# A change to a kernel

A Trainium2 kernel in raw Bass. Each change is traced through the code before it is run; then its result is given, and at the end why.

## The inputs

From the reference program:

~~~python
D_MODEL = 1024
BATCH = 1
SEQ = 256
DEPTH = 1
D_CONV = D_MODEL // 2
CONV_WIDTH = 31
M_INNER = D_MODEL // 2
M_HEADS = 4
M_HEAD_DIM = M_INNER // M_HEADS
QK_CONV_WIDTH = 4
CHUNK = 64
N_GROUPS = 4
E_PER_GROUP = 8
N_EXPERTS = N_GROUPS * E_PER_GROUP
TOP_K = 2
D_EXPERT = D_MODEL // 2
EXPERT_ROWS = 128
RMS_EPS = 1e-6
LN_EPS = 1e-5
IN_WIDTHS = (D_CONV, D_CONV, M_INNER, M_INNER, M_INNER, M_INNER, M_HEADS, M_HEADS, D_MODEL, D_MODEL)
D_IN = 2 * D_CONV + 4 * M_INNER + 2 * M_HEADS + 2 * D_MODEL
DEPTH_2 = 2
N_MIXERS = 2
GRID_W = 64
Q_BLOCK = 128
EPS = 1e-6
A_HEAD_DIM = 64
A_N_HEADS = D_MODEL // (2 * A_HEAD_DIM)
A_ROT = A_HEAD_DIM // 4
ROPE_THETA_1D = 500000.0
B_HEAD_DIM = 128
B_N_HEADS = D_MODEL // B_HEAD_DIM
B_N_KV = max(1, B_N_HEADS // 4)
B_GROUP = B_N_HEADS // B_N_KV
ROPE_THETA_AXIAL = 10000.0
D_FF = -(-8 * D_MODEL // (3 * 256)) * 256
N_A_LAYERS = (DEPTH_2 + 1) // 2
N_B_LAYERS = DEPTH_2 // 2
_drawn_inputs = setup_inputs
def setup_inputs(seed=0):
    out = dict(first_inputs(seed))
    for name, value in second_inputs(seed + 1).items():
        if name != "x":
            out[name + "_2"] = value
    return out
def setup_inputs(seed=0):
    import zlib
    import numpy as np
    out = dict(_drawn_inputs(seed))
    spreads = {}
    factors = {'b_ada': 2.771,
     'g_norm1': 8.0,
     'conv_dw_b': 7.345,
     'conv_ln_g': 8.0,
     'conv_ln_b': 8.0,
     'qk_conv_b': 8.0,
     'm_norm_g': 8.0,
     'g_norm2': 4.695,
     'b_rg': 8.0,
     'b_re': 8.0,
     'g_final': 2.686,
     'ada_b_2': 3.516,
     'norm1_g_2': 8.0,
     'norm2_g_2': 7.205,
     'a_lam_k1_2': 3.836,
     'a_lam_q2_2': 64.0,
     'a_lam_k2_2': 200.0,
     'a_subln_g_2': 8.0,
     'b_qnorm_g_2': 8.0,
     'b_knorm_g_2': 8.0,
     'final_g_2': 7.167}
    for name, (base, spread) in spreads.items():
        noise = np.random.default_rng([zlib.crc32(name.encode()), seed]).standard_normal(out[name].shape)
        drawn = base * np.exp(spread * noise) if base else spread * noise
        out[name] = __import__('jax').numpy.asarray(drawn.astype(out[name].dtype))
    for name, factor in factors.items():
        out[name] = (out[name] * factor).astype(out[name].dtype)
    return out
~~~

## The kernel

This version passes the check below. Parts that the changes do not touch are left out, as marked.

~~~python
from contextlib import ExitStack
import concourse.bass as bass
from concourse import mybir
F32 = mybir.dt.float32
I32 = mybir.dt.int32
ALU = mybir.AluOpType
ACT = mybir.ActivationFunctionType
AX = mybir.AxisListType
P = 128
S = 256
TT = S // P
D = 1024
KC = D // P
DC = D // 2
CC = DC // P
NH = 4
CONV_W = 31
QK_W = 4
NG, EPG = 4, 8
# ... lines 20 to 25 stand in the diff
RMS_EPS = 1e-6
LN_EPS = 1e-5
A_HEADS, A_HD, A_ROT = 8, 64, 16
B_HEADS, B_KV, B_HD = 8, 2, 128
D_FF = 2816
FJ = D_FF // (2 * P)
LAM_INIT = 0.2
NS = 6
SLOT = 4096
# ... lines 35 to 43 stand in the diff
        for _ in range(pairs[j]):
            plan[f"ada{m}"] = g
            m += 1
            g += 2
    for name, n in (("conv_out", 1), ("m_out", 1), ("w_out", 2), ("moe", 3 * NBLK), ("a_qkv", 6), ("a_o", 2),
                    ("ffn0", 2 * FJ), ("b_qkv", 3), ("b_o", 2), ("ffn1", 2 * FJ)):
        plan[name] = g
        g += n
    plan["end"] = g
    return plan, pairs
# ... lines 54 to 71 left out
def build(nc, a, out):
    plan, pairs_after = stream_plan()
# ... lines 74 to 80 left out
    mod_dram = nc.dram_tensor("mod_rows", [3, 6, D], F32, kind="Internal").ap()
    with ExitStack() as ctx:
        def sb(name, shape, dt=F32):
            return ctx.enter_context(nc.sbuf_tensor(name, shape, dt))
        def sem(name):
            return ctx.enter_context(nc.semaphore(name))
        bank = [ctx.enter_context(nc.psum_tensor(f"bank{i}", [P, 512], F32)) for i in range(8)]
        acc = bank[0:4]
        tpb = bank[4:6]
# ... lines 90 to 92 left out
        x = sb("x", [P, TT, D])
        h = sb("h", [P, TT, D])
        hT = sb("hT", [P, KC, S])
        mod = sb("mod", [P, 6, D])
        gvec = sb("gvec", [P, D])
        arow = sb("arow", [P, 2, D])
        part = sb("part", [P, 2, 512])
        ident = sb("ident", [P, P])
        ones = sb("ones", [P, P])
        sel = sb("sel", [P, 1])
        before = sb("before", [P, P])
        cap = sb("cap", [P, S])
        iota = sb("iota", [P, 2, R])
        iota4 = sb("iota4", [P, NG])
        iota32 = sb("iota32", [P, NE])
# ... lines 108 to 113 stand in the diff
        col = sb("col", [P, CC, 45])
        csb = sb("csb", [P, 16, 32])
        subcol = sb("subcol", [P, 1])
# ... lines 117 to 122 left out
        bifs = sb("bif", [P, 2])
        bif = bifs[HP:HP + NH, :]
# ... lines 125 to 127 left out
        def view(n, *dims):
            v = phase[:, top[0]:top[0] + n]
            top[0] += n
            assert top[0] <= PHASE, top[0]
            if len(dims) == 2:
                return v.rearrange("p (a b) -> p a b", b=dims[1])
            if len(dims) == 3:
                return v.rearrange("p (a b c) -> p a b c", b=dims[1], c=dims[2])
            if len(dims) == 4:
                return v.rearrange("p (a b c d) -> p a b c d", b=dims[1], c=dims[2], d=dims[3])
            return v
        UP, QP = S + CONV_W - 1, S + QK_W - 1
        upad = view(CC * UP, CC, UP)
        uacc = view(CC * S, CC, S)
        cacc = view(CC * S, CC, S)
        qpad = view(CC * QP, CC, QP)
        kpad = view(CC * QP, CC, QP)
        vm = view(TT * NH * (P + 1), TT, NH, P + 1)
        hm = view(TT * DC, TT, DC)
# ... lines 147 to 149 left out
        wif = view(KC * 8, KC, 8)
        rmcol = view(16, 2, TT, NH)
# ... lines 152 to 157 stand in the diff
        sgb = mod[:, 3:5, :]
        so = mod[:, 5, :].rearrange("p (t n) -> p t n", t=TT)
# ... lines 160 to 203 left out
        tmp = part
        wc = part[:, :, :].rearrange("p b (t n) -> p b t n", t=TT)
        full = [sem(f"ring_full{i}") for i in range(NS)]
# ... lines 207 to 217 stand in the diff
        sq_done, rstd_done, h_done, x_done = (sem(n) for n in ("sq_done", "rstd_done", "h_done", "x_done"))
        tp_full, tp_free = sem("tp_full"), sem("tp_free")
        g_full = sem("gemm_full")
        g_free = {"act": sem("gemm_free_act"), "dve": sem("gemm_free_dve")}
        gates_full, gates_done, gr_ready = sem("gates_full"), sem("gates_done"), sem("gate_rows_ready")
        gx_done = sem("gate_exp_done")
        qk_conv, qk_silu = sem("qk_conv"), sem("qk_silu")
        u_ready, ud_ready, usq_ready, ln_sqrt, un_ready, ut_ready = (
            sem(n) for n in ("u_ready", "u_centred", "u_squared", "ln_sqrt", "u_normed", "uT_ready"))
        st_full, st_free = sem("st_full"), sem("st_free")
        arg_ready, e_ready, pt_ready = sem("arg_ready"), sem("e_ready"), sem("pt_ready")
        hm_c, hm_sq, hm_var, hm_rstd, hm_ready = (sem(n) for n in ("hm_centred", "hm_squared", "hm_var", "hm_rstd", "hm_ready"))
        merged = sem("merged")
        g_exp, m_ready, routed = sem("route_exp"), sem("m_ready"), sem("routed")
        ovf_ready = sem("ovf_ready")
        gu_full, silu_done, hh_done, tr_full, tr_done, y_full, y_done = (
            sem(n) for n in ("gu_full", "silu_done", "hh_done", "tr_full", "tr_done", "y_full", "y_done"))
        pw_ready, ga_full, ga_done, moe_full = (sem(n) for n in ("pw_ready", "ga_full", "ga_done", "moe_full"))
        rope_done, lam_ready, lam_exp = sem("rope_done"), sem("lam_ready"), sem("lam_exp")
        s_full, mx_done, e_done, w_done = (sem(n) for n in ("s_full", "mx_done", "e_done", "w_done"))
        pv_full, pv_read = sem("pv_full"), sem("pv_read")
        o_done, o_sq, o_var, o_rstd, o_ready = (sem(n) for n in ("o_done", "o_sq", "o_var", "o_rstd", "o_ready"))
        f_full, fs_done, f_done, facc_full = (sem(n) for n in ("f_full", "fs_done", "f_done", "facc_full"))
        out_done = sem("out_done")
        def wait_item(pe, g, i=None, per=0):
            v = 16 * (g // NS + 1)
            if i is not None:
                assert per % NS == 0
                v = v + i * (16 * per // NS)
# ... lines 247 to 252 stand in the diff
                pe.wait_ge(g_free[who], emptied[k - 4])
        def used_before(name):
            end = len(gplan) if name is None else gindex[(name, 0)]
            return sum(who == "dve" for _, _, who in gplan[:end])
        def bank_of(name, j):
            return acc[gindex[(name, j)] % 4]
        def filled(eng, name, j):
            eng.wait_ge(g_full, gindex[(name, j)] + 1)
        def read(eng, name, j):
            k = gindex[(name, j)]
            eng.wait_ge(g_free[gplan[k][2]], emptied[k])
        def wait_x(eng, version, t=TT - 1):
            if version == 0:
                eng.wait_ge(x_in, 16)
            else:
                eng.wait_ge(x_done, TT * (version - 1) + t + 1)
        block = ctx.enter_context(nc.Block())
        @block.sync
        def _(sp):
            def load(dst, src, g, i=None, per=0, sems=full):
                if i is None:
                    if g >= NS:
                        sp.wait_ge(ring_used, g - NS + 1)
                else:
                    sp.wait_ge(ring_used, i * per + (g - NS + 1))
# ... lines 278 to 306 stand in the diff
                load(slot(g, KC, 512), kxn(a["w_in"][0])[:, :, c0:c0 + 512], g)
                for _ in range(2 * pairs_after[j]):
                    ada(n)
                    n += 1
            g = plan["conv_out"]
            load(slot(g, 4, D), kxn(a["w_conv_out"][0]), g)
            g = plan["m_out"]
            load(slot(g, 4, D), kxn(a["w_m_out"][0]), g)
            for j in range(2):
                g = plan["w_out"] + j
                load(slot(g, KC, 512), kxn(a["w_out"][0])[:, :, j * 512:(j + 1) * 512], g)
# ... lines 318 to 327 left out
            sp.wait_ge(ovf_ready, 1)
# ... lines 329 to 333 left out
            with sp.Else():
                for s_ in range(NS):
                    g = max(z for z in range(plan["moe"] + 3 * MAIN) if z % NS == s_)
                    sp.wait_ge(full[s_], 16 * (g // NS + 1))
                    sp.sem_inc(full[s_], 16 * (3 * SPILL // NS))
                sp.sem_inc(ring_used, 3 * SPILL)
# ... lines 340 to 345 left out
            def ffn(l):
                wi = a["f_w_in_2"][l].rearrange("(c p) (u n) -> p c u n", p=P, u=2)
                wo = a["f_w_out_2"][l].rearrange("(j m p) n -> j p m n", p=P, m=2)
                base = plan[f"ffn{l}"]
                def gu(j, g, i=None):
                    s = ring[:, g % NS, :].rearrange("p (c u n) -> p c u n", u=2, n=2 * P)
                    load(s[:, :, 0, :], wi[:, :, 0, bass.ds(j * (2 * P), 2 * P)], g, i, 6, gate_full)
                    sp.dma_start(s[:, :, 1, :], wi[:, :, 1, bass.ds(j * (2 * P), 2 * P)]).then_inc(full[g % NS], 16)
# ... lines 354 to 358 left out
                with sp.Fori(0, (FJ - 2) // 3) as i:
                    for s in range(3):
                        gu(i * 3 + (2 + s), base + 3 + 2 * s, i)
                        dn(i * 3 + (1 + s), base + 4 + 2 * s, i)
                dn(FJ - 1, base + 2 * FJ - 1)
            ffn(0)
            for j in range(3):
                g = plan["b_qkv"] + j
                load(slot(g, KC, 512), kxn(a["b_w_qkv_2"][0])[:, :, j * 512:(j + 1) * 512], g)
            for j in range(2):
                g = plan["b_o"] + j
                load(slot(g, KC, 512), kxn(a["b_w_o_2"][0])[:, :, j * 512:(j + 1) * 512], g)
            ffn(1)
        @block.gpsimd
        def _(pool):
            steps = [0]
            def step(ins):
                ins.then_inc(pool_step, 1)
                steps[0] += 1
# ... lines 378 to 387 stand in the diff
            step(pool.memset(upad[:, :, 0:CONV_W - 1], 0.0))
            step(pool.memset(qpad[:, :, 0:QK_W - 1], 0.0))
# ... lines 390 to 405 stand in the diff
                           allow_small_or_imprecise_dtypes=True))
            step(pool.iota(iota32[:, :], pattern=[[1, NE]], base=0, channel_multiplier=0,
                           allow_small_or_imprecise_dtypes=True))
            step(pool.iota(iotab[:, :, :], pattern=[[1, SPILL], [0, NE]], base=0, channel_multiplier=0,
# ... lines 410 to 427 stand in the diff
                     a["final_g_2"].rearrange("(o d) -> o d", o=1)]
            def load_gain(n):
                if n == 3:
                    wait_x(pool, 3)
                elif n >= 1:
                    pool.wait_ge(g_used, n if n <= 2 else n - 1)
                pool.dma_start(gvec[:, :], gains[n].broadcast_to([P, D])).then_inc(g_in, 16)
            def root(n_out, src, tmp_, width, eps, done):
                step(pool.tensor_scalar(tmp_, src, 1.0 / width, eps, ALU.mult, ALU.add))
                settle()
                n = tmp_.shape[-1]
                pool.tensor_tensor(n_out, tmp_, half[:, 0:1].to_broadcast([P, n]), ALU.pow).then_inc(done, 1)
# ... lines 440 to 456 stand in the diff
            pool.wait_ge(merged, 1)
            for v in range(3, 6):
                load_mod(0, v)
# ... lines 460 to 462 left out
            pool.dma_start(rbias[:, 0:NG], a["b_rg"].broadcast_to([P, NG])).then_inc(wr_in, 16)
            pool.dma_start(rbias[:, NG:36], a["b_re"].broadcast_to([P, NE])).then_inc(wr_in, 16)
            for v in range(3):
                load_mod(1, v)
            pool.wait_ge(h_done, 4)
            load_gain(2)
            for v in range(3, 5):
                load_mod(1, v)
# ... lines 471 to 476 left out
            def block_rows(q, i):
# ... lines 478 to 486 left out
                pool.tensor_tensor(pos4, pos4, rows64[:, 0:1].to_broadcast([P, 2 * TT]), ALU.subtract).then_inc(block_step, 1)
# ... lines 488 to 524 left out
            for v, name in enumerate(("a_lam_q1_2", "a_lam_k1_2", "a_lam_q2_2", "a_lam_k2_2")):
                pool.dma_start(lamv[:, v, :], a[name].broadcast_to([P, A_HD])).then_inc(att_in, 16)
# ... lines 527 to 544 left out
            pool.dma_start(qkg[:, 0, :], a["b_qnorm_g_2"].broadcast_to([P, P])).then_inc(att_in, 16)
            pool.dma_start(qkg[:, 1, :], a["b_knorm_g_2"].broadcast_to([P, P])).then_inc(att_in, 16)
# ... lines 547 to 558 left out
        def _(pe):
# ... lines 560 to 564 left out
            def fill(srcs, idn=P):
                k = n_tp[0]
                if k >= 2:
                    pe.wait_ge(tp_free, k - 1)
                for j, (src, c0) in enumerate(srcs):
                    rows_, cols_ = src.shape[0], src.shape[-1]
                    last = pe.transpose(tpb[k % 2][0:cols_, c0:c0 + rows_], src, ident[0:rows_, 0:rows_])
                last.then_inc(tp_full, 1)
                n_tp[0] += 1
            def turned():
                pe.wait_ge(tp_free, n_tp[0])
            def output(name, j):
                k = n_g[0]
                assert gplan[k][0:2] == (name, j), (gplan[k], name, j)
# ... lines 579 to 588 stand in the diff
                    g = plan[f"ada{m}"] + w
                    wait_item(pe, g)
                    if n == 0:
                        pe.wait_ge(csb_ready, 1)
                    if n >= 2:
                        pe.wait_ge(part_sb, n - 1)
                    s = slot(g, KC, 512)
                    v = 0 if m < 6 else 8
                    for k in (0, 2, 4, 6, 1, 3, 5, 7):
                        q = k // 2
                        last = pe.matmul(sc[w][32 * q:32 * q + 32, :], csb[:, v + k, :], s[:, k, :],
                                         start=(k % 2 == 0), stop=(k % 2 == 1))
                        if k == 0:
                            pay(last)
# ... lines 603 to 618 stand in the diff
                    for u in range(2):
                        fill([(h[:, t, (4 * u + c) * P:(4 * u + c + 1) * P], c * P) for c in range(4)])
                turned()
# ... lines 622 to 632 left out
            def by_tokens(name, j, t, lhs, rhs, kc):
                o = output(name, j)
                for k in range(kc):
                    last = pe.matmul(o[:, :], lhs[:, k, t * P:(t + 1) * P], rhs[:, k, :],
                                     start=(k == 0), stop=(k == kc - 1))
                    if k == 0:
# ... lines 639 to 650 stand in the diff
                for k in range(KC):
                    last = pe.matmul(tpb[0][HP:HP + NH, z * S:(z + 1) * S], wif[:, k, 4 * z:4 * z + 4], hT[:, k, :],
# ... lines 653 to 659 stand in the diff
                wait_item(pe, g)
                for u in range(2):
                    if j < 4:
# ... lines 663 to 668 left out
                for _ in range(pairs_after[j]):
                    if held:
                        combine(held.pop(0))
                    partial(m)
# ... lines 673 to 685 left out
            pe.wait_ge(gr_ready, 1)
            pe.wait_ge(row_done, 36)
# ... lines 688 to 695 left out
            def scores(hd):
                if hd == 0:
                    pe.wait_ge(qk_silu, 2 * CC)
# ... lines 699 to 721 left out
            pe.wait_ge(ut_ready, CC)
# ... lines 723 to 763 left out
            pe.matmul(o[:, 2 * NE:3 * NE], ones[:, :], mm_[:, 1, :], start=False, stop=True).then_inc(g_full, 1)
# ... lines 765 to 855 left out
            for z in range(2):
                pe.wait_ge(rope_done, z + 1)
                for t in range(TT):
                    for u in range(2):
                        src = (qsb, ksb)[z]
# ... lines 861 to 911 left out
            def swiglu(l):
                base = plan[f"ffn{l}"]
# ... lines 914 to 947 left out
                down_(0, base + 2, 0, True).then_inc(ring_used, 1)
                with pe.Fori(0, (FJ - 2) // 3) as i:
                    for s_ in range(3):
                        gate_up(2 + s_, base + 3 + 2 * s_, i * 3 + (2 + s_), i=i)
                        down_((1 + s_) % 3, base + 4 + 2 * s_, i * 3 + (1 + s_), False, i).then_inc(ring_used, 1)
                down_((FJ - 1) % 3, base + 2 * FJ - 1, FJ - 1, False, stop=True).then_inc(facc_full, 1)
# ... lines 954 to 992 left out
        def _(act):
            n_tp, steps = [0], [0]
            def empty(fn):
                k = n_tp[0]
                act.wait_ge(tp_full, k + 1)
                fn(tpb[k % 2]).then_inc(tp_free, 1)
                n_tp[0] += 1
            def chunks(bank_):
                return bank_[:, :].rearrange("p (c n) -> p c n", c=4)
            def to_feature_major(dst):
                for t in range(TT):
                    for u in range(2):
                        empty(lambda b: act.copy(dst[:, 4 * u:4 * u + 4, t * P:(t + 1) * P], chunks(b)))
            def squares(n):
                for t in range(TT):
                    wait_x(act, n, t)
                    act.activation(h[:, t, :], x[:, t, :], ACT.Square, accum_out=stat[:, n, t:t + 1]).then_inc(sq_done, 1)
            def take(name, j, dst, src, func=ACT.Copy, scale=1.0):
                filled(act, name, j)
                act.activation(dst, src(bank_of(name, j)), func, scale=scale).then_inc(g_free["act"], 1)
            two = lambda b: b[:, :].rearrange("p (c n) -> p c n", c=2)
            whole = lambda b: b[:, :]
            def vectors(b):
# ... lines 1016 to 1023 stand in the diff
            act.wait_ge(act_step, 1)
            act.activation(grow[:, 2, :], grow[:, 2, :], ACT.Ln, bias=1.0).then_inc(gx_done, 1)
            for j in range(2):
                take("glu_b", j, cacc[:, 2 * j:2 * j + 2, :], two, ACT.Sigmoid)
            for name, pad in (("q", qpad), ("k", kpad)):
                for j in range(2):
# ... lines 1030 to 1047 stand in the diff
            act.activation(cacc[:, :, :], uacc[:, :, :], ACT.Square).then_inc(usq_ready, 1)
            filled(act, "lnvar", 0)
            act.activation(ln[:, 1, :], bank_of("lnvar", 0)[:, 0:S], ACT.Sqrt, bias=eps5[:, 0:1], scale=1.0 / DC)\
# ... lines 1051 to 1056 left out
            for hd in range(NH):
# ... lines 1058 to 1060 left out
            for c in range(CC):
                act.activation(uT[:, c, :], uacc[:, c, :], ACT.Silu, bias=col[:, c, 33:34], scale=col[:, c, 32:33])\
                   .then_inc(ut_ready, 1)
            act.wait_ge(hm_c, 1)
            act.activation(cacc[:, :, :], hm[:, :, :].rearrange("p t (a n) -> p (t a) n", a=2), ACT.Square).then_inc(hm_sq, 1)
# ... lines 1066 to 1079 left out
            def gathered(half_, b, n):
                act.wait_ge(ga_full, n)
                act.copy(xg[:, b, 4 * half_:4 * half_ + 4, :], chunks(tpb[0])).then_inc(ga_done, 1)
            gathered(0, 0, 1)
            gathered(1, 0, 2)
            def four_blocks(i):
                for q in range(BODY):
                    act.wait_ge(gu_full, i * BODY + (q + 1))
                    act.activation(sg, sc[0][:, 0:256], ACT.Silu).then_inc(silu_done, 1)
# ... lines 1089 to 1107 left out
            def a_exp(hd):
                act.wait_ge(mx_done, hd + 1)
                for c in range(2):
                    for t in range(TT):
                        j = 2 * c + t
                        act.activation(ex[:, hd % 2, c, t, :], score_banks[hd % 2][c][:, t * S:(t + 1) * S], ACT.Exp,
                                       bias=nmx[:, hd % 2, j:j + 1], accum_out=ssum[:, hd % 2, j:j + 1]).then_inc(e_done, 1)
# ... lines 1115 to 1129 left out
            def swiglu(l):
                def silu(m, v):
                    act.wait_ge(f_full, v)
                    act.activation(fs[:, m, :], sc[m][:, 0:S], ACT.Silu).then_inc(fs_done, 1)
# ... lines 1134 to 1153 left out
            def b_exp(hd):
                act.wait_ge(mx_done, A_HEADS + hd + 1)
                for t in range(TT):
                    act.activation(ex[:, hd % 2, 0, t, :], sc[hd % 2][:, t * S:(t + 1) * S], ACT.Exp,
                                   bias=nmx[:, hd % 2, t:t + 1], scale=B_HD ** -0.5,
# ... lines 1159 to 1174 left out
        def _(dve):
            steps = [0]
            def step(ins):
                ins.then_inc(dve_step, 1)
                steps[0] += 1
                return steps[0]
            def settle(n=None):
                dve.wait_ge(dve_step, steps[0] if n is None else n)
            def bc(ap, shape):
                return ap.to_broadcast(shape)
            def parts(m):
                for w in range(2):
                    n = 2 * m + w
# ... lines 1188 to 1210 stand in the diff
                    settle(s[t])
                    dve.tensor_tensor(h[:, t, :], h[:, t, :], mod[:, sh, :], ALU.add).then_inc(h_done, 1)
# ... lines 1213 to 1219 stand in the diff
            dve.wait_ge(gates_full, 1)
            dve.wait_ge(small_in, 48)
            li, lf, lt, ng, rr, mr = (grow[:, z, :] for z in range(6))
            step(dve.tensor_scalar(li, tpb[0][HP:HP + NH, 0:S], bif[:, 0:1], None, ALU.add))
# ... lines 1224 to 1245 stand in the diff
                    for c in range(CC):
                        w = col[:, c, col0 + stride * j:col0 + stride * j + 1]
                        src = pad[:, c, j:j + S]
                        if j == 0:
                            ins = dve.tensor_scalar(dst[:, c, :], src, w, col[:, c, bias_col:bias_col + 1], ALU.mult, ALU.add)
                        else:
                            settle(last_of[key, c])
                            ins = dve.scalar_tensor_tensor(dst[:, c, :], src, w, dst[:, c, :], ALU.mult, ALU.add)
# ... lines 1254 to 1257 left out
            def u_taps(j0, j1):
                taps(upad, uacc, j0, j1, CONV_W, 0, 1, 31, "u", u_ready)
            def q_conv(z):
                read(dve, ("q", "k")[z], 1)
                if z:
                    dve.wait_ge(qk_silu, CC)
                taps((qpad, kpad)[z], cacc, 0, QK_W, QK_W, 35 + z, 2, 43 + z, ("q", "k")[z], qk_conv)
            def glu():
                for j in range(2):
                    filled(dve, "glu_a", j)
                    read(dve, "glu_b", j)
                    two = bank_of("glu_a", j)[:, :].rearrange("p (c n) -> p c n", c=2)
                    dve.tensor_tensor(upad[:, 2 * j:2 * j + 2, CONV_W - 1:UP], two, cacc[:, 2 * j:2 * j + 2, :], ALU.mult)\
# ... lines 1271 to 1279 stand in the diff
                rows_(m)
            filled(dve, "lnsum", 0)
            dve.tensor_scalar(ln[:, 0, :], bank_of("lnsum", 0)[:, 0:S], 1.0 / DC, None, ALU.mult).then_inc(g_free["dve"], 1)
            read(dve, "lnsum", 0)
            dve.wait_ge(u_ready, CC)
            dve.tensor_tensor(uacc[:, :, :], uacc[:, :, :], bc(ln[:, 0:1, :], [P, CC, S]), ALU.subtract).then_inc(ud_ready, 1)
# ... lines 1286 to 1323 left out
            dve.tensor_tensor(uacc[:, :, :], uacc[:, :, :], bc(ln[:, 0:1, :], [P, CC, S]), ALU.mult).then_inc(un_ready, 1)
# ... lines 1325 to 1329 left out
            dve.tensor_tensor(hv, hv, bc(mst[:, 0:8].unsqueeze(2), [P, 8, P]), ALU.subtract).then_inc(hm_c, 1)
# ... lines 1331 to 1352 left out
            def residual(name, l):
                dve.wait_ge(mod_in[2], 16 * (l + 1))
# ... lines 1355 to 1364 left out
            def add_sums(l):
                dve.wait_ge(mod_in[5], 16 * (l + 1))
# ... lines 1367 to 1382 left out
            dve.tensor_tensor(lg, bank_of("route", 0)[:, 0:72].rearrange("p (t n) -> p t n", t=TT),
                              bc(rbias.unsqueeze(1), [P, TT, 36]), ALU.add).then_inc(g_free["dve"], 1)
# ... lines 1385 to 1390 left out
            dve.tensor_tensor(c(4, 4), gl, bc(c(16), [P, TT, NG]), ALU.subtract).then_inc(g_exp, 1)
# ... lines 1392 to 1415 left out
            dve.tensor_tensor(c(20), c(19), c(18), ALU.subtract).then_inc(g_exp, 1)
# ... lines 1417 to 1456 left out
            def four_blocks(i):
                for q in range(BODY):
# ... lines 1459 to 1461 left out
                    dve.tensor_copy(trs, tpb[1][:, :]).then_inc(tr_done, 1)
# ... lines 1463 to 1468 left out
            with dve.If(spilled > 0):
                with dve.Fori(MAIN // BODY, NBLK // BODY) as i:
# ... lines 1471 to 1477 stand in the diff
                dve.scalar_tensor_tensor(x[:, t, :], x[:, t, :], rstd[:, 2, t:t + 1], gvec[:, :], ALU.mult, ALU.mult)\
                   .then_inc(x_done, 1)
# ... lines 1480 to 1484 left out
            settle()
            dve.tensor_reduce(lam[:, 0:2], lamv[:, 0:3:2, :], AX.X, ALU.add).then_inc(lam_ready, 1)
            def rotate(x1, x2, cos, sin, t4, last=None):
# ... lines 1488 to 1491 left out
                settle()
# ... lines 1493 to 1547 left out
            dve.tensor_tensor(ov, ov, bc(hst[:, 32:48].unsqueeze(2), [P, 16, P]), ALU.mult).then_inc(o_ready, 1)
# ... lines 1549 to 1592 left out
            def b_take(hd):
                dve.wait_ge(pv_full, A_HEADS + hd + 1)
                dve.tensor_tensor(osb[:, :, hd * P:(hd + 1) * P],
                                  acc[hd % 2][:, 0:2 * P].rearrange("p (t n) -> p t n", t=TT),
                                  bc(rsum[:, hd % 2, 0:2].unsqueeze(2), [P, TT, P]), ALU.mult).then_inc(pv_read, 1)
# ... lines 1598 to 1605 left out
                if hd >= 1:
                    b_take(hd - 1)
            b_take(B_HEADS - 1)
# ... lines 1609 to 1615 stand in the diff
                dve.scalar_tensor_tensor(h[:, t, :], x[:, t, :], rstd[:, 7, t:t + 1], gvec[:, :], ALU.mult, ALU.mult)\
                   .then_inc(o_done, 1)
_INS = ["x", "c", "w_ada", "b_ada", "g_norm1", "w_in", "b_if", "conv_dw_w", "conv_dw_b", "conv_ln_g", "conv_ln_b",
        "w_conv_out", "qk_conv_w", "qk_conv_b", "m_norm_g", "w_m_out", "w_out", "g_norm2", "w_rg", "b_rg", "w_re",
        "b_re", "w_e_gate", "w_e_up", "w_e_down", "g_final", "c_2", "ada_w_2", "ada_b_2", "norm1_g_2", "norm2_g_2",
        "a_w_qkv_2", "a_w_o_2", "a_lam_q1_2", "a_lam_k1_2", "a_lam_q2_2", "a_lam_k2_2", "a_subln_g_2", "b_w_qkv_2",
# ... lines 1622 to 1648 left out
~~~

## The check

Each version is built for the chip and then run in the instruction-level simulator with its race detector on. The run must end, and the outputs must be finite and agree with the reference within bounds. A version can fail by a data race, a semaphore race, a deadlock, NaN or inf, wrong values, a read of memory that it has not written, or a refusal by the build. The simulator fills memory that was never written with NaN and refuses most reads of bytes that still belong to an earlier tile.

## Change 1, to the kernel above

~~~diff
--- before.py
+++ after.py
@@ -20,6 +20,7 @@
 NE = NG * EPG
 R = 64
 MAIN = NE
+FIRST = 2
 SPILL = 8
 NBLK = MAIN + SPILL
 BODY = 4
@@ -35,9 +36,10 @@
 PHASE = 10372
 BIG = 1e30
 def stream_plan():
-    pairs = [2, 2] + [1] * 8
-    plan = {f"ada{m}": 2 * m for m in range(6)}
-    m, g = 6, 12
+    pairs = [1, 1, 2, 2, 2, 2, 2, 2, 1, 1]
+    assert FIRST + sum(pairs) == 18
+    plan = {f"ada{m}": 2 * m for m in range(FIRST)}
+    m, g = FIRST, 2 * FIRST
     for j in range(10):
         plan[f"w_in{j}"] = g
         g += 1
@@ -108,6 +110,8 @@
         iotab = sb("iotab", [P, SPILL, NE])
         rows = hT[0:45, 0:2, :].rearrange("p a n -> p (a n)")
         rows2 = hT[0:17, 2, 0:P]
+        BP = 32
+        biases = arow[BP:BP + 18, 0, :]
         HP = 96
         grow = arow[HP:HP + NH, :, :].rearrange("p a n -> p (a n)")[:, 0:6 * S].rearrange("p (a n) -> p a n", n=S)
         headsel = arow[HP:HP + NH, 1, 2 * S:D].rearrange("p (a n) -> p a n", n=P)
@@ -152,6 +156,7 @@
         emcol = view(8, TT, NH)
         mst = view(64)
         ln = view(2 * S, 2, S)
+        selall = view(P)
         uT = phase[:, 0:CC * S].rearrange("p (a b) -> p a b", b=S)
         hmT = qpad[:, :, 0:S]
         sga = h
@@ -207,11 +212,11 @@
         gate_full = [sem(f"gate_full{i}") for i in range(NS)]
         ring_used = sem("ring_used")
         x_in, rows_in, small_in, wr_in, rope_in, att_in = (sem(n) for n in ("x_in", "rows_in", "small_in", "wr_in", "rope_in", "att_in"))
-        g_in, g_used = sem("g_in"), sem("g_used")
-        bias_in = [sem(f"bias_in{i}") for i in range(2)]
-        mod_out = sem("mod_out")
+        g0_in, g_in, g_used = sem("g0_in"), sem("g_in"), sem("g_used")
+        rows2_in, bias0_in, bias_in = sem("rows2_in"), sem("bias0_in"), sem("bias_in")
+        mod_out = [sem(f"mod_out{i}") for i in range(4)]
         mod_in = [sem(f"mod_in{v}") for v in range(6)]
-        consts = sem("consts")
+        ident_ready, consts = sem("ident_ready"), sem("consts")
         pool_step, block_step, dve_step, act_step = (sem(n) for n in ("pool_step", "block_step", "dve_step", "act_step"))
         cols_ready, csb_ready = sem("cols_ready"), sem("csb_ready")
         part_full, part_sb, row_full, row_done = (sem(n) for n in ("part_full", "part_sb", "row_full", "row_done"))
@@ -247,6 +252,11 @@
             pe.wait_ge(full[g % NS], v)
         def slot(g, c, n):
             return ring[:, g % NS, 0:c * n].rearrange("p (c n) -> p c n", n=n)
+        def mod_row(m):
+            q = 64 * (m // 2 % 2)
+            return arow[q:q + 1, m % 2, :]
+        def wait_stored(eng, m):
+            eng.wait_ge(mod_out[m % 4], 16 * ((m - FIRST) // 4 + 1))
         def wait_empty(pe, k):
             if k >= 4:
                 who = gplan[k - 4][2]
@@ -278,29 +288,35 @@
                 sp.dma_start(dst, src).then_inc(sems[g % NS], 16)
             def kxn(w):
                 return w.rearrange("(c p) n -> p c n", p=P)
-            sp.dma_start(rows2[0:8, :], a["c"].rearrange("o (c p) -> (o c) p", p=P)).then_inc(rows_in, 16)
-            sp.dma_start(rows2[8:16, :], a["c_2"].rearrange("o (c p) -> (o c) p", p=P)).then_inc(rows_in, 16)
-            sp.dma_start(rows2[16:17, :], a["a_subln_g_2"]).then_inc(rows_in, 16)
-            sp.dma_start(x[:, :, :], a["x"][0].rearrange("(t p) d -> p t d", p=P)).then_inc(x_in, 16)
+            sp.dma_start(rows2[0:8, :], a["c"].rearrange("o (c p) -> (o c) p", p=P)).then_inc(rows2_in, 16)
+            sp.dma_start(rows2[8:16, :], a["c_2"].rearrange("o (c p) -> (o c) p", p=P)).then_inc(rows2_in, 16)
+            sp.dma_start(rows2[16:17, :], a["a_subln_g_2"]).then_inc(rows2_in, 16)
             def ada(n):
                 w = a["w_ada"][0] if n < 12 else a["ada_w_2"][(n - 12) // 12]
                 g = plan[f"ada{n // 2}"] + n % 2
                 load(slot(g, KC, 512), kxn(w)[:, :, (n % 12) * 512:(n % 12 + 1) * 512], g)
-            for n in range(12):
-                ada(n)
-                if n == 0:
-                    sp.dma_start(rows[0:31, :], a["conv_dw_w"][0]).then_inc(rows_in, 16)
-                    sp.dma_start(rows[31:32, :], a["conv_dw_b"]).then_inc(rows_in, 16)
-                    sp.dma_start(rows[32:33, :], a["conv_ln_g"]).then_inc(rows_in, 16)
-                    sp.dma_start(rows[33:34, :], a["conv_ln_b"]).then_inc(rows_in, 16)
-                    sp.dma_start(rows[34:35, :], a["m_norm_g"]).then_inc(rows_in, 16)
-                    sp.dma_start(rows[35:43, :], a["qk_conv_w"][0].rearrange("t (h n) -> (t h) n", h=2)).then_inc(rows_in, 16)
-                    sp.dma_start(rows[43:45, :], a["qk_conv_b"][0].rearrange("(h n) -> h n", h=2)).then_inc(rows_in, 16)
-                    for z in range(2):
-                        sp.dma_start(bif[:, z:z + 1], a["b_if"][0, NH * z:NH * z + NH].rearrange("(h o) -> h o", o=1))\
-                          .then_inc(small_in, 16)
-                    sp.dma_start(wif, kxn(a["w_in"][0])[:, :, 6 * DC:6 * DC + 8]).then_inc(small_in, 16)
-            n = 12
+            ada(0)
+            sp.dma_start(x[:, :, :], a["x"][0].rearrange("(t p) d -> p t d", p=P)).then_inc(x_in, 16)
+            ada(1)
+            sp.dma_start(mod[:, 0:FIRST, :], a["b_ada"][0:1, 0:FIRST * D].rearrange("o (v d) -> o v d", v=FIRST)
+                         .broadcast_to([P, FIRST, D])).then_inc(bias0_in, 16)
+            sp.dma_start(gvec[:, :], a["g_norm1"].broadcast_to([P, D])).then_inc(g0_in, 16)
+            ada(2)
+            sp.dma_start(rows[0:31, :], a["conv_dw_w"][0]).then_inc(rows_in, 16)
+            sp.dma_start(rows[31:32, :], a["conv_dw_b"]).then_inc(rows_in, 16)
+            sp.dma_start(rows[32:33, :], a["conv_ln_g"]).then_inc(rows_in, 16)
+            sp.dma_start(rows[33:34, :], a["conv_ln_b"]).then_inc(rows_in, 16)
+            sp.dma_start(rows[34:35, :], a["m_norm_g"]).then_inc(rows_in, 16)
+            sp.dma_start(rows[35:43, :], a["qk_conv_w"][0].rearrange("t (h n) -> (t h) n", h=2)).then_inc(rows_in, 16)
+            sp.dma_start(rows[43:45, :], a["qk_conv_b"][0].rearrange("(h n) -> h n", h=2)).then_inc(rows_in, 16)
+            ada(3)
+            for z in range(2):
+                sp.dma_start(bif[:, z:z + 1], a["b_if"][0, NH * z:NH * z + NH].rearrange("(h o) -> h o", o=1))\
+                  .then_inc(small_in, 16)
+            sp.dma_start(wif, kxn(a["w_in"][0])[:, :, 6 * DC:6 * DC + 8]).then_inc(small_in, 16)
+            sp.dma_start(biases[0:6, :], a["b_ada"].rearrange("l (v d) -> (l v) d", d=D)).then_inc(bias_in, 16)
+            sp.dma_start(biases[6:18, :], a["ada_b_2"].rearrange("l (v d) -> (l v) d", d=D)).then_inc(bias_in, 16)
+            n = 2 * FIRST
             for j in range(10):
                 g = plan[f"w_in{j}"]
                 c0 = j * 512 if j < 6 else j * 512 + 8
@@ -378,10 +394,19 @@
             def settle():
                 pool.wait_ge(pool_step, steps[0])
             step(pool.memset(ident[:, :], 0.0))
+            settle()
+            pool.affine_select(out=ident[:, :], in_=ident[:, :], compare_op=ALU.not_equal, fill=1.0, base=0,
+                               pattern=[[-1, P]], channel_multiplier=1).then_inc(ident_ready, 1)
+            step(pool.memset(selall[:, :], 0.0))
+            step(pool.memset(sel[:, :], 0.0))
+            for q in range(4):
+                settle()
+                step(pool.memset(selall[32 * q:32 * q + 1, :], 1.0))
+                step(pool.memset(sel[32 * q:32 * q + 1, :], 1.0))
+            settle()
             step(pool.memset(ones[:, :], 1.0))
             step(pool.memset(before[:, :], 1.0))
             step(pool.memset(cap[:, :], 0.0))
-            step(pool.memset(sel[:, :], 0.0))
             step(pool.memset(half[:, :], -0.5))
             step(pool.memset(eps5[:, :], LN_EPS))
             step(pool.memset(rows64[:, :], float(R)))
@@ -390,16 +415,10 @@
             step(pool.memset(kpad[:, :, 0:QK_W - 1], 0.0))
             step(pool.memset(vm[:, :, :, P:P + 1], 1.0))
             settle()
-            step(pool.affine_select(out=ident[:, :], in_=ident[:, :], compare_op=ALU.not_equal, fill=1.0, base=0,
-                                    pattern=[[-1, P]], channel_multiplier=1))
             step(pool.affine_select(out=before[:, :], in_=before[:, :], compare_op=ALU.is_gt, fill=0.0, base=0,
                                     pattern=[[1, P]], channel_multiplier=-1))
             step(pool.affine_select(out=cap[:, 0:P], in_=cap[:, 0:P], compare_op=ALU.is_ge, fill=-BIG, base=0,
                                     pattern=[[1, P]], channel_multiplier=-1))
-            for q in range(4):
-                settle()
-                step(pool.memset(sel[32 * q:32 * q + 1, :], 1.0))
-            settle()
             step(pool.iota(iota[:, :, :], pattern=[[0, 2], [1, R]], base=0, channel_multiplier=0,
                            allow_small_or_imprecise_dtypes=True))
             step(pool.iota(iota4[:, :], pattern=[[1, NG]], base=0, channel_multiplier=0,
@@ -410,18 +429,11 @@
                            allow_small_or_imprecise_dtypes=True))
             settle()
             pool.tensor_tensor(half[:, :], half[:, :], ones[:, 0:1], ALU.mult).then_inc(consts, 1)
-            def bias(m):
-                l, v = m // 6, m % 6
-                if m >= 2:
-                    pool.wait_ge(mod_out, 16 * (m - 1))
-                src = a["b_ada"][0:1] if l == 0 else a["ada_b_2"][l - 1:l]
-                pool.dma_start(arow[32 * l:32 * l + 1, m % 2, :], src[:, v * D:(v + 1) * D]).then_inc(bias_in[m % 2], 16)
             def store_row(m):
-                l, v = m // 6, m % 6
                 pool.wait_ge(row_done, 2 * (m + 1))
-                pool.dma_start(mod_dram[l, v:v + 1, :], arow[32 * l:32 * l + 1, m % 2, :]).then_inc(mod_out, 16)
+                pool.dma_start(mod_dram[m // 6, m % 6:m % 6 + 1, :], mod_row(m)).then_inc(mod_out[m % 4], 16)
             def load_mod(l, v):
-                pool.wait_ge(mod_out, 16 * (6 * l + v + 1))
+                wait_stored(pool, 6 * l + v)
                 pool.dma_start(mod[:, v, :], mod_dram[l, v:v + 1, :].broadcast_to([P, D])).then_inc(mod_in[v], 16)
             gains = [a["g_norm1"], a["g_norm2"], a["g_final"].rearrange("(o d) -> o d", o=1), a["norm1_g_2"][0:1],
                      a["norm2_g_2"][0:1], a["norm1_g_2"][1:2], a["norm2_g_2"][1:2],
@@ -440,17 +452,11 @@
             def norm_root(n):
                 pool.wait_ge(sq_done, TT * (n + 1))
                 root(rstd[:, n, :], stat[:, n, :], stat2[:, n, :], D, RMS_EPS, rstd_done)
-            bias(0)
-            bias(1)
-            load_gain(0)
             norm_root(0)
-            for m in range(18):
+            for m in range(FIRST, 18):
                 store_row(m)
-                if m + 2 < 18:
-                    bias(m + 2)
-                if m < 3:
-                    load_mod(0, m)
-                if m == 3:
+                if m == 4:
+                    load_mod(0, 2)
                     load_gain(1)
             pool.wait_ge(hm_var, 1)
             root(mst[:, 24:32], mst[:, 8:16], mst[:, 16:24], P, LN_EPS, hm_rstd)
@@ -579,10 +585,9 @@
                 wait_empty(pe, k)
                 n_g[0] += 1
                 return acc[k % 4]
-            pe.wait_ge(consts, 1)
-            pe.wait_ge(rows_in, 16 * 10)
+            pe.wait_ge(ident_ready, 1)
+            pe.wait_ge(rows2_in, 16 * 3)
             fill([(rows2, 0)])
-            fill([(rows[:, c * P:(c + 1) * P], 45 * c) for c in range(CC)])
             def partial(m):
                 for w in range(2):
                     n = 2 * m + w
@@ -603,16 +608,23 @@
                     last.then_inc(part_full, 1)
                     owed[0] += 1
             def combine(m):
-                l = m // 6
-                if m == 6:
+                if m == FIRST:
                     pe.wait_ge(gates_done, 1)
+                    pe.wait_ge(bias_in, 16 * 2)
+                q = 64 * (m // 2 % 2)
                 for w in range(2):
                     n = 2 * m + w
                     pe.wait_ge(part_sb, n + 1)
                     if n >= 2:
                         pe.wait_ge(row_done, n - 1)
-                    pe.matmul(tpb[w][32 * l:32 * l + 1, :], sel[:, 0:1], part[:, w, :], start=True, stop=True)\
-                        .then_inc(row_full, 1)
+                    if m < FIRST:
+                        last = pe.matmul(tpb[w][:, :], selall[:, :], part[:, w, :], start=True, stop=True)
+                    else:
+                        o = tpb[w][q:q + 1, :]
+                        pe.matmul(o, sel[:, 0:1], part[:, w, :], start=True, stop=False)
+                        last = pe.matmul(o, ident[BP:BP + 18, BP + m:BP + m + 1], biases[:, w * 512:(w + 1) * 512],
+                                         start=False, stop=True)
+                    last.then_inc(row_full, 1)
             def norm_turn(k):
                 for t in range(TT):
                     pe.wait_ge(h_done, 2 * k + t + 1)
@@ -639,12 +651,15 @@
                         pay(last)
                 last.then_inc(g_full, 1)
             partial(0)
+            pe.wait_ge(rows_in, 16 * 7)
+            fill([(rows[:, c * P:(c + 1) * P], 45 * c) for c in range(CC)])
             turned()
-            for m in range(6):
+            pe.wait_ge(consts, 1)
+            for m in range(FIRST):
                 combine(m)
-                if m < 5:
+                if m + 1 < FIRST:
                     partial(m + 1)
-            pe.wait_ge(row_done, 12)
+            pe.wait_ge(row_done, 2 * FIRST)
             norm_turn(0)
             pe.wait_ge(small_in, 48)
             for z in range(2):
@@ -653,7 +668,7 @@
                                      start=(k == 0), stop=(k == KC - 1))
             last.then_inc(gates_full, 1)
             names = ["glu_a", "glu_b", "q", "k", "v", "o", "ga", "ga", "gb", "gb"]
-            m = 6
+            m = FIRST
             held = []
             for j, name in enumerate(names):
                 g = plan[f"w_in{j}"]
@@ -1016,8 +1031,8 @@
                 act.activation(csb[:, :, :], b[:, 0:16].unsqueeze(2).to_broadcast([P, 16, 32]), ACT.Silu).then_inc(csb_ready, 1)
                 return act.activation(subcol[:, :], b[:, 16:17], ACT.Copy, scale=1.0 - LAM_INIT)
             empty(vectors)
+            squares(0)
             empty(lambda b: act.copy(col[:, :, :], b[:, 0:CC * 45].rearrange("p (c n) -> p c n", c=CC)))
-            squares(0)
             to_feature_major(hT)
             act.wait_ge(gates_done, 2)
             act.activation(grow[:, 2, :], grow[:, 2, :], ACT.Exp).then_inc(act_step, 1)
@@ -1030,18 +1045,18 @@
                     if name == "q" and j == 0:
                         act.wait_ge(consts, 1)
                     take(name, j, pad[:, 2 * j:2 * j + 2, QK_W - 1:QP], two)
-            for t in range(TT):
-                take("v", t, vm[:, t, :, 0:P], chunks)
             for c in range(CC):
                 act.wait_ge(qk_conv, c + 1)
                 act.activation(qpad[:, c, 0:S], cacc[:, c, :], ACT.Silu).then_inc(qk_silu, 1)
             for t in range(TT):
+                take("v", t, vm[:, t, :, 0:P], chunks)
+            for c in range(CC):
+                act.wait_ge(qk_conv, CC + c + 1)
+                act.activation(kpad[:, c, 0:S], cacc[:, c, :], ACT.Silu).then_inc(qk_silu, 1)
+            for t in range(TT):
                 take("o", t, so[:, t, :], whole, ACT.Sigmoid)
             for j in range(4):
                 take("ga", j, sga[:, j % 2, (j // 2) * 512:(j // 2 + 1) * 512], whole, ACT.Sigmoid)
-            for c in range(CC):
-                act.wait_ge(qk_conv, CC + c + 1)
-                act.activation(kpad[:, c, 0:S], cacc[:, c, :], ACT.Silu).then_inc(qk_silu, 1)
             for j in range(4):
                 take("gb", j, sgb[:, j % 2, (j // 2) * 512:(j // 2 + 1) * 512], whole, ACT.Sigmoid)
             act.wait_ge(ud_ready, 1)
@@ -1188,23 +1203,38 @@
                     dve.wait_ge(part_full, n + 1)
                     dve.tensor_copy(part[:, w, :], sc[w][:, :]).then_inc(part_sb, 1)
             def rows_(m):
-                l = m // 6
-                dve.wait_ge(bias_in[m % 2], 16 * (m // 2 + 1))
+                if m == 0:
+                    dve.wait_ge(bias0_in, 16)
+                if m >= FIRST + 4:
+                    wait_stored(dve, m - 4)
+                q = 64 * (m // 2 % 2)
                 for w in range(2):
                     n = 2 * m + w
                     dve.wait_ge(row_full, n + 1)
-                    o = arow[32 * l:32 * l + 1, m % 2, w * 512:(w + 1) * 512]
-                    dve.tensor_tensor(o, tpb[w][32 * l:32 * l + 1, :], o, ALU.add).then_inc(row_done, 1)
+                    if m < FIRST:
+                        o = mod[:, m, w * 512:(w + 1) * 512]
+                        dve.tensor_tensor(o, tpb[w][:, :], o, ALU.add).then_inc(row_done, 1)
+                    else:
+                        dve.tensor_copy(mod_row(m)[:, w * 512:(w + 1) * 512], tpb[w][q:q + 1, :]).then_inc(row_done, 1)
+            def wait_mod(l, v):
+                n = l + (v >= FIRST)
+                if n:
+                    dve.wait_ge(mod_in[v], 16 * n)
+                else:
+                    dve.wait_ge(row_done, 2 * (v + 1))
             def gain(n, l, v):
-                dve.wait_ge(g_in, 16 * (n + 1))
-                dve.wait_ge(mod_in[v], 16 * (l + 1))
+                if n:
+                    dve.wait_ge(g_in, 16 * n)
+                else:
+                    dve.wait_ge(g0_in, 16)
+                wait_mod(l, v)
                 dve.scalar_tensor_tensor(mod[:, v, :], mod[:, v, :], 1.0, gvec[:, :], ALU.add, ALU.mult).then_inc(g_used, 1)
             def norm(n, l, k, first):
                 sh, scl = (0, 1) if first else (3, 4)
                 gain(n, l, scl)
                 dve.wait_ge(g_used, k + 1)
                 dve.wait_ge(rstd_done, n + 1)
-                dve.wait_ge(mod_in[sh], 16 * (l + 1))
+                wait_mod(l, sh)
                 s = [step(dve.scalar_tensor_tensor(h[:, t, :], x[:, t, :], rstd[:, n, t:t + 1], mod[:, scl, :],
                                                    ALU.mult, ALU.mult)) for t in range(TT)]
                 for t in range(TT):
@@ -1213,7 +1243,7 @@
             dve.wait_ge(consts, 1)
             dve.tensor_copy(headsel[:, :, :], bc(ident[HP:HP + NH, HP:HP + NH].unsqueeze(2), [NH, NH, P])).then_inc(dve_step, 1)
             steps[0] += 1
-            for m in range(6):
+            for m in range(FIRST):
                 parts(m)
                 rows_(m)
             norm(0, 0, 0, True)
@@ -1224,22 +1254,19 @@
             dve.tensor_scalar(lf, tpb[0][HP:HP + NH, S:2 * S], bif[:, 1:2], None, ALU.add).then_inc(gates_done, 1)
             dve.wait_ge(gates_done, 1)
             dve.scalar_tensor_tensor(lt, lf, -1.0, lf, ALU.mult, ALU.min).then_inc(gates_done, 1)
-            parts(6)
-            rows_(6)
-            parts(7)
-            rows_(7)
-            dve.wait_ge(gx_done, 1)
-            step(dve.scalar_tensor_tensor(lf, lf, 0.0, lt, ALU.min, ALU.subtract))
-            settle()
-            one = bc(ones[HP:HP + NH, 0:1], [NH, S])
-            step(dve.tensor_tensor_scan(mr, one, lf, 0.0, ALU.mult, ALU.add))
-            settle()
-            step(dve.tensor_tensor(rr, li, mr, ALU.subtract))
-            settle()
-            step(dve.tensor_tensor_scan(lt, rr, rr, 0.0, ALU.max, ALU.max))
-            settle()
-            step(dve.tensor_scalar(ng, lt, -1.0, None, ALU.mult))
-            dve.tensor_tensor(mr, mr, lt, ALU.add).then_inc(gr_ready, 1)
+            def gate_scans():
+                dve.wait_ge(gx_done, 1)
+                step(dve.scalar_tensor_tensor(lf, lf, 0.0, lt, ALU.min, ALU.subtract))
+                settle()
+                one = bc(ones[HP:HP + NH, 0:1], [NH, S])
+                step(dve.tensor_tensor_scan(mr, one, lf, 0.0, ALU.mult, ALU.add))
+                settle()
+                step(dve.tensor_tensor(rr, li, mr, ALU.subtract))
+                settle()
+                step(dve.tensor_tensor_scan(lt, rr, rr, 0.0, ALU.max, ALU.max))
+                settle()
+                step(dve.tensor_scalar(ng, lt, -1.0, None, ALU.mult))
+                dve.tensor_tensor(mr, mr, lt, ALU.add).then_inc(gr_ready, 1)
             last_of = {}
             def taps(pad, dst, j0, j1, width, col0, stride, bias_col, key, done=None):
                 for j in range(j0, j1):
@@ -1271,9 +1298,9 @@
                        .then_inc(g_free["dve"], 1)
                 read(dve, "glu_a", 1)
             dve.wait_ge(tp_free, 2)
-            slices = {9: glu, 10: lambda: q_conv(0), 11: lambda: u_taps(0, 5), 12: lambda: q_conv(1)}
-            slices.update({13 + i: (lambda i=i: u_taps(5 + 5 * i, 10 + 5 * i if i < 4 else CONV_W)) for i in range(5)})
-            for m in range(8, 18):
+            slices = {2: gate_scans, 3: glu, 4: lambda: q_conv(0), 5: lambda: u_taps(0, 3), 6: lambda: q_conv(1)}
+            slices.update({7 + i: (lambda i=i: u_taps(3 + 3 * i, 6 + 3 * i if i < 9 else CONV_W)) for i in range(10)})
+            for m in range(FIRST, 18):
                 parts(m)
                 if m in slices:
                     slices[m]()
@@ -1471,7 +1498,7 @@
                     four_blocks(i)
             dve.wait_ge(moe_full, 1)
             add_sums(0)
-            dve.wait_ge(g_in, 16 * 3)
+            dve.wait_ge(g_in, 16 * 2)
             dve.wait_ge(rstd_done, 3)
             for t in range(TT):
                 dve.wait_ge(x_done, 2 * TT)
@@ -1609,7 +1636,7 @@
             residual("bo", 2)
             norm(6, 2, 5, False)
             swiglu(1)
-            dve.wait_ge(g_in, 16 * 8)
+            dve.wait_ge(g_in, 16 * 7)
             dve.wait_ge(rstd_done, 8)
             for t in range(TT):
                 dve.wait_ge(x_done, 7 * TT)
~~~

### Trace

1. Hunks in order.
- FIRST=2; `pairs` sums to 16, and the plan starts with two ada pairs.
- New `biases` = arow[32:50, 0, :]; new `selall` in the phase buffer.
- Semaphores: g0_in, rows2_in, bias0_in, bias_in, four mod_out, ident_ready.
- `mod_row` and `wait_stored` are added.
- SP prologue is reordered; b_ada rows 0 and 1 are broadcast into mod, g_norm1 into gvec.
- Pool: ident first, selall/sel early, `bias(m)` and `load_gain(0)` removed, stores from m=2.
- PE: rows2 fill, then partial(0), then the rows fill; combine gets two forms.
- ACT: squares(0) moves before the col copy; v, silu, o are reordered.
- DVE: rows_, wait_mod, gain, gate_scans, slices; g_in constants drop by one.

2. Plan and ring. 1+1+2·6+1+1 = 16, and 2+16 = 18 pairs. The 36 ada items plus 10 w_in items are unchanged, so later bases keep their residue mod 6. SP issues ada(0..3), then w_in0 at g=4, then ada(4), ada(5) at g=5,6, matching `plan["ada2"]`=5. PE starts its loop with `m = FIRST`. The orders agree.

3. Does everything fit? Printed views take 1144+1024+1024+1036+1036+1032+1024+64+16+8+64+512 = 7984 floats, and selall makes 8112. The views of lines 147 to 149 are left out, so the total against 10372 cannot be formed; growth is 128 floats.

4. Do rows collide in arow? mod_row uses partition 0 for m=4,5,8,9 and partition 64 for m=2,3,6,7, with column half m%2. The period is 4. biases sit on 32..49 and grow/headsel on 96..99. The sets are disjoint.

5. Row reuse. m=2 stores to mod_out[2] and waits value 16. m=6 waits 16·(4//4+1)=32 on the same semaphore. m=17 waits 16·4 on mod_out[1], fed by 5, 9, 13, 17. DVE runs `wait_stored(dve, m - 4)` before writing row m, and the store of m needs row_done from that write. Two stores on one semaphore are therefore never in flight together, and no wait has two possible meanings.

6. mod readiness. For l=0, v=0,1 DVE waits row_done 2 or 4, after its own adds. `load_mod(0, 2)` gives mod_in[2]=16, which `residual` expects as 16·(l+1). For l=1, v=0 the count is 1 and that load is the first one on mod_in[0]; for v=3 the count is 2 after loads at l=0 and l=1. l=2, v=0 wants 32. All match. sgb and so use mod 3..5, apart from the early 0..2.

7. Gains. gain 0 uses g0_in. load_gain(1..7) make g_in 16..112; gain(n) waits 16n, the direct uses wait 32 and 112. load_gain(1) waits g_used 1, so gvec is not overwritten while gain 0 reads it.

8. PE prologue. The rows2 fill waits ident_ready and 48 on rows2_in (three DMAs). partial(0) needs csb_ready, produced by `empty(vectors)`. Seven rows DMAs give 112. Could ACT's squares(0) before the col copy block `turned()`? It needs only x_in, issued by SP after ada(0) with no wait. It closes. The two fills take tpb[0] and tpb[1], released before combine(0).

9. selall. Pool clears it, settles, and writes ones to partitions 0, 32, 64, 96, settling between. With part carrying a partial sum in each quadrant, the product gives the full sum on all 128 output partitions, one 2 KiB bank. PE waits consts first, DVE waits bias0_in before adding in place, and combine(1) waits row_done. norm_turn(0) reuses tpb only after row_done 4.

10. combine for m≥2. The output is partition 0 or 64 of tpb[w]. The first matmul has start=True, the second start=False with the same columns, so bits set by the first make it accumulate. Stationary ident[32:50, 32+m] and moving biases both start at partition 32; element i is 1 only at i=m. Rows 0..5 are b_ada and 6..17 are ada_b_2, as indexed. m=17 reads column 49. bias_in 32 covers both DMAs. Do the two matmuls count as different row tiles of one tiling mode in a bank, which the Trainium skill on PSUM warns of? The first spans all 128 rows, so it is not a narrow tile beside another and shares row group 32 with the second; matmuls complete in program order. gates_done 1 guards the gate values in tpb[0].

11. Does DVE race on ident after consts alone? The affine_select now signals ident_ready, not pool_step. Each Pool core takes its next instruction only after its share of the last, and, by the Trainium skill on GPSIMD, completion needs all eight cores, writes landed. The last constant operation completing after several settles therefore follows the affine_select. PE waits ident_ready directly.

12. Deadlock trips. PE: glu_a (acc0,1), partial(2); glu_b (acc2,3), combine(2), partial(3); q needs acc0,1 freed by glu, in DVE trip m=3 after parts(3). That needs partial(3), already issued, and rows_(2), whose combine(2) is issued. Then combine(3), partial(4), combine(4), partial(5). DVE m=4 runs q_conv(0) on q already taken by ACT. k is output before combine(5); q_conv(1) at m=6 waits qk_silu 4, which ACT gives after taking k and qk_conv 4. PE's outputs for k do not need m=6. ga at banks 0,1 needs v taken, after silu q; ga 2,3 needs o taken, after silu k from m=6, while combine(6) is issued at j=3 and later pairs let DVE pass. No cycle appears. gate_scans waits gx_done, which ACT gives before glu_b.

13. Counts behind the reorder. ACT's bank takes still run glu_b, q, k, v, o, ga, gb, so `emptied` holds. silu k reads cacc before Square overwrites it. Taps: 0-3, then 3+3i up to 30, then 30-31, covering 31 with none repeated. tp_free 2 still covers col. row_done reaches 36.

14. Exact order of hidden lines 663 to 685 is not printed; the visible pop-then-partial pattern fits every count. Riskiest are the ident read after consts, closed by step 11, and the reuse of arow rows, closed by `wait_stored(dve, m - 4)`. The forecast is a pass.

Verdict before the run: it passes the check (chance of passing: 86 in 100).

### Result

The version passed the check.

## Why change 1 passed

A near version failed with a data race:

~~~text
RaceCondition: Single-core race (core 0)
READ(part) without proper synchronization with prior op WRITE(part) which is DVE instruction #4, but this READ is only synchronized with DVE instructions through #3.
Prior Instruction I-4582 : DVE TensorCopy wait:S[part_full]>=3 out=[dt.float32@part_set:[[1024, 128], [1, 512]]] in=[dt.float32@bank6_set:[[512, 128], [1, 512]]]  update:S[part_sb]++1
[cut]
~~~

From that version to this one (the hunks that bear on the fault; 8 others are left out):

~~~diff
--- before.py
+++ after.py
@@ -652,9 +654,10 @@
             pe.wait_ge(rows_in, 16 * 7)
             fill([(rows[:, c * P:(c + 1) * P], 45 * c) for c in range(CC)])
-            partial(1)
             turned()
             pe.wait_ge(consts, 1)
             for m in range(FIRST):
                 combine(m)
+                if m + 1 < FIRST:
+                    partial(m + 1)
             pe.wait_ge(row_done, 2 * FIRST)
             norm_turn(0)
@@ -1240,5 +1246,4 @@
             for m in range(FIRST):
                 parts(m)
-            for m in range(FIRST):
                 rows_(m)
             norm(0, 0, 0, True)
~~~

The easiest break is the reuse of `part`. `parts(m)` writes `part[:, w, :]` with no index on m, so pairs 0 and 1 share both halves. In combine, `pe.wait_ge(part_sb, n + 1)` sets a lower bound only and cannot hold back the next write.

What holds it is the DVE loop that runs `parts(m)` and then `rows_(m)`. `dve.wait_ge(row_full, n + 1)` makes DVE see row_full 1 and 2, so both combine(0) matmuls have read `part`, before `parts(1)` writes it. On PE, `combine(m)` now comes before `partial(m + 1)`, but the printed waits do not require that: `partial(1)` waits only for part_sb 1 and 2, which `parts(0)` gives, so either PE order would run. The DVE order is what protects `part`.

The near version called `partial(1)` before any combine and ran `parts` for both pairs ahead of `rows_`. I-4582 waits part_full>=3, which is n=2: pair 1, w=0. Counting the headsel copy as DVE #1 and pair 0's copies as #2 and #3, it is #4. The message does not name the reader, but the printed waits fit combine(0), w=0, which reads the half that #4 writes. Its own wait on part_sb 1 covers DVE only through #2; the `pe.wait_ge(part_sb, n - 1)` in the earlier `partial(1)`, at n=3, waits for part_sb 2 and so brings PE to #3, the number in the message. The deciding rule, from the message and the code, is that a read must be ordered against a later overwrite of its buffer.

The trace in hindsight. The forecast was right. Step 12's trip order and step 9's walk through the first combines came nearest, but no step asked who may overwrite `part` between `parts(m)` and combine(m). Step 14 ranked ident and the arow rows as riskiest, and the near run shows that `part` was a real risk left untested. Recounted: 18 pairs, 112 for rows_in, 64 on mod_out[1] at m=17, 8112 listed floats, 31 taps. The pass settles step 14's doubt about the unprinted loop order for the simulator. It settles step 3's space doubt for the build, and leaves step 10's row-tile question on the chip not run.

To carry over. When a change moves producers ahead of consumers in a prologue, check every single-buffered staging tile for a wait that holds the next write until the previous read has completed; a count that only says the data is ready does not do this.
